# A change to a kernel

A Trainium2 kernel in raw Bass. Each change is traced through the code before it is run; then its result is given, and at the end why.

## The inputs

From the reference program:

~~~python
D_MODEL = 1024
BATCH = 1
SEQ = 512
DEPTH = 1
CHUNK = 64
MIX_WIDTH = D_MODEL
POOL_WIDTH = MIX_WIDTH // 2
POOL_WINDOWS = (2, 4, 8, 16)
POOL_GROUPS = len(POOL_WINDOWS)
POOL_GROUP_DIM = POOL_WIDTH // POOL_GROUPS
ATTN_WIDTH = MIX_WIDTH - POOL_WIDTH
HEAD_DIM = 64
N_Q_HEADS = ATTN_WIDTH // HEAD_DIM
N_KV_HEADS = 2
GQA_GROUP = N_Q_HEADS // N_KV_HEADS
KV_WIDTH = N_KV_HEADS * HEAD_DIM
WINDOW = 128
WINDOW_CHUNKS = max(1, int(round(WINDOW / CHUNK)))
IN_WIDTH = POOL_WIDTH + ATTN_WIDTH + 2 * KV_WIDTH
PEER_HEADS = 8
PEER_NKEYS = 128
PEER_EXPERTS = PEER_NKEYS * PEER_NKEYS
PEER_TOPK = 16
PEER_QDIM = 256
PEER_HALF = PEER_QDIM // 2
PEER_TOKEN_BLOCK = 128
PLE_DIM = 256
LN_EPS = 1e-5
DEEPNORM_ALPHA = (2.0 * DEPTH) ** 0.25
DEEPNORM_BETA = (8.0 * DEPTH) ** -0.25
kernel_name = "hybrid_pool_swa_peer_deepnorm"
_drawn_inputs = setup_inputs
def setup_inputs(seed: int = 0) -> dict:
    key = jax.random.key(seed)
    ks = jax.random.split(key, 24)
    f32 = jnp.float32
    D = D_MODEL
    nrm = lambda k, shape, sc: jax.random.normal(k, shape, f32) * sc
    return {
        "x": nrm(ks[0], (BATCH, SEQ, D), 1.0),
        "p": nrm(ks[1], (DEPTH, BATCH, SEQ, PLE_DIM), 1.0),
        "ln_in_g": 1.0 + nrm(ks[2], (D,), 0.02),
        "ln_in_b": nrm(ks[3], (D,), 0.02),
        "w_in": nrm(ks[4], (DEPTH, D, IN_WIDTH), D ** -0.5),
        "pool_w": nrm(ks[5], (DEPTH, POOL_GROUPS, POOL_GROUP_DIM, POOL_GROUP_DIM), POOL_GROUP_DIM ** -0.5),
        "pool_scale": 1.0 + nrm(ks[6], (DEPTH, POOL_WIDTH), 0.02),
        "attn_sinks": nrm(ks[7], (DEPTH, N_Q_HEADS), 0.5),
        "w_o": nrm(ks[8], (DEPTH, MIX_WIDTH, D), MIX_WIDTH ** -0.5 * DEEPNORM_BETA),
        "ln1_g": 1.0 + nrm(ks[9], (DEPTH, D), 0.02),
        "ln1_b": nrm(ks[10], (DEPTH, D), 0.02),
        "peer_wq": nrm(ks[11], (DEPTH, D, PEER_HEADS * PEER_QDIM), D ** -0.5),
        "peer_subkeys": nrm(ks[12], (DEPTH, PEER_HEADS, 2, PEER_NKEYS, PEER_HALF), PEER_HALF ** -0.5),
        "peer_u": nrm(ks[13], (DEPTH, PEER_EXPERTS, D), D ** -0.5),
        "peer_v": nrm(ks[14], (DEPTH, PEER_EXPERTS, D), DEEPNORM_BETA),
        "ple_w": nrm(ks[15], (DEPTH, PLE_DIM, D), PLE_DIM ** -0.5 * DEEPNORM_BETA),
        "ple_gate_w": nrm(ks[16], (DEPTH, D, D), D ** -0.5),
        "ple_gate_b": nrm(ks[17], (DEPTH, D), 0.01),
        "ln2_g": 1.0 + nrm(ks[18], (DEPTH, D), 0.02),
        "ln2_b": nrm(ks[19], (DEPTH, D), 0.02),
    }
def setup_inputs(seed=0):
    import zlib
    import numpy as np
    out = dict(_drawn_inputs(seed))
    spreads = {}
    factors = {'pool_scale': 2.742,
     'attn_sinks': 18.644,
     'ple_gate_b': 57.938,
     'ln2_g': 8.472,
     'ln2_b': 8.285}
    for name, (base, spread) in spreads.items():
        noise = np.random.default_rng([zlib.crc32(name.encode()), seed]).standard_normal(out[name].shape)
        drawn = base * np.exp(spread * noise) if base else spread * noise
        out[name] = __import__('jax').numpy.asarray(drawn.astype(out[name].dtype))
    for name, factor in factors.items():
        out[name] = (out[name] * factor).astype(out[name].dtype)
    return out
~~~

## The kernel

This version passes the check below. Parts that the changes do not touch are left out, as marked.

~~~python
from contextlib import ExitStack
import numpy as np
import concourse.bass as bass
from concourse import mybir
F32 = mybir.dt.float32
F16 = mybir.dt.float16
U32 = mybir.dt.uint32
ALU = mybir.AluOpType
ACT = mybir.ActivationFunctionType
AX = mybir.AxisListType
P = 128
D = 1024
T = 512
TT = T // P
ND = TT - 1
TD = ND * P
KD = D // P
HALF = 512
CHUNK = 64
HD = 64
NCH = T // CHUNK
# ... lines 22 to 25 left out
HEADS = 8
K = 16
NKEY = 128
# ... lines 29 to 37 left out
RING = 4
# ... lines 39 to 58 left out
T_ALL = T_LATE + N_LATE
# ... lines 60 to 81 left out
def norm_order(stage):
    return FINAL_ORDER if stage == 2 else range(TT)
def turn_bank(stage, i):
    return i % 4 if stage else (0, 1, 2, 3, 5, 6, 7, 0)[i]
def norm_batch(stage, i):
    return i // 2 if stage == 0 else 2 + TT * (stage - 1) + i
# ... lines 88 to 110 left out
def at_least(eng, sem, value):
    if isinstance(value, int) and value <= 0:
        return
    eng.wait_ge(sem, value)
def layer(nc, tiles, u_rows, v_rows, x, ple_in, ple_w, norms, gate_b, small, pool_w, subkeys, alibi, ident, iota_oh, iota_k,
          out):
    gelu_dram = nc.dram_tensor("gelu_scratch", [STORED, P, VG, TD], F32, kind="Internal").ap()
    gates_dram = nc.dram_tensor("gates_scratch", [GCH, P, P, TOK], F32, kind="Internal").ap()
    with ExitStack() as ctx:
# ... lines 120 to 123 left out
        bank = ctx.enter_context(nc.psum_tensor("bank", [P, 8, HALF], F32))
        raw = sb("raw", [P, RING, D])
        cut = sb("cut", [P, RING, 2, D], F16)
        hn = sb("hn", [P, TT, D])
# ... lines 128 to 146 left out
        ident_sb = sb("ident_sb", [P, P])
# ... lines 148 to 163 left out
        kT = part([CHUNK + T])
        vT = part([CHUNK + T])
# ... lines 166 to 173 left out
        probs = part([2, TT, P])
# ... lines 175 to 184 left out
        queries = part([2, T])
        subkeys_sb = part([2 * HEADS, NKEY])
        replaced = part([2 * TT, NKEY])
        sums = part([TT, N_CAND])
# ... lines 189 to 200 left out
        picked = part([3, TT, HEADS * K])
# ... lines 202 to 238 left out
        def halves_of(t):
            return cut_end[t.n - T_END] if isinstance(t.n, int) and t.n >= T_END else cut[:, t.slot]
        def free_slot(eng, t):
            if not (isinstance(t.n, int) and t.n >= T_END):
                at_least(eng, tile_used, t.n - RING + 1)
        def weight_halves(i, slot):
            end = N_BOTH + N_LATE - RING
            return weight_end[:, i - end] if isinstance(i, int) and i >= end else weight_cut[:, slot]
# ... lines 247 to 255 left out
        centred_first = sem("centred_first")
# ... lines 257 to 290 left out
        def _(sp):
            def load(t):
                at_least(sp, lo_cut, t.plus(1 - RING).n)
                src = tiles[t.n] if isinstance(t.n, int) else tiles[bass.ds(t.n, 1)].rearrange("a p n -> (a p) n")
                sp.dma_start(raw[:, t.slot, :], src).then_inc(tile_in[t.slot], 16)
            def store_gelu(group, slot, expert):
                sp.wait_ge(columns_out, N_IN + N_Q + 1 + expert)
                dst = gelu_dram[group, :, slot, :] if isinstance(group, int) else \
                    gelu_dram[bass.ds(group, 1), :, slot, :].rearrange("a p t -> (a p) t")
                sp.dma_start(dst, gelu_out[:, slot, :]).then_inc(gelu_stored[slot], 16)
            def load_gates(group, first, parity):
                at_least(sp, weight_done, VG * (group - 1))
                sp.dma_start(gates_in[:, parity],
                             gates_dram[:, :, bass.ds(first, VG), :].rearrange("c p e t -> p c e t")
                             ).then_inc(gates_loaded[parity], 16)
            def load_gelu(group, parity):
                src = gelu_dram[group] if isinstance(group, int) else \
                    gelu_dram[bass.ds(group, 1)].rearrange("a p e t -> (a p) e t")
                sp.dma_start(gelu_in[:, parity], src).then_inc(gelu_loaded[parity], 16)
            def load_norms(stage):
                at_least(sp, norm_done, TT * stage)
                sp.dma_start(norm_rows[:], norms[stage].partition_broadcast(P)).then_inc(norms_in, 16)
            for t in range(TT):
                sp.dma_start(hn[:, t, :], x[t * P:(t + 1) * P, :]).then_inc(x_in[t], 16)
            sp.dma_start(ident_sb[:], ident).then_inc(ident_in, 16)
# ... lines 316 to 333 left out
            sp.dma_start(subkeys_sb, subkeys).then_inc(subkeys_in, 16)
# ... lines 335 to 346 left out
            def store_gates(chunk, s, target):
                sp.wait_ge(gates_out, target)
                dst = gates_dram[chunk] if isinstance(chunk, int) else \
                    gates_dram[bass.ds(chunk, 1)].rearrange("a p n t -> (a p) n t")
                sp.dma_start(dst, gate_chunk[:, s]).then_inc(gates_stored[s], 16)
            def build_gates(it):
                for s in range(2):
                    for j in range(4):
# ... lines 355 to 359 left out
                        if j == 1 and s == 0 and not (isinstance(it, int) and it == 0):
# ... lines 361 to 375 left out
            def both(e):
                for p in range(8):
                    t = Tile(T_BOTH + 2 + 16 * e + 2 * p) if isinstance(e, int) else Tile(T_BOTH + 2 + 2 * p, 16, e)
# ... lines 379 to 381 left out
                    if p % 4 == 2:
                        s = p // 4
                        if isinstance(e, int) and e == EIGHTS - 1:
# ... lines 385 to 397 left out
            def late(e):
                fixed = isinstance(e, int)
# ... lines 400 to 416 left out
            def store_rows(t, cols):
                sp.dma_start(out[t * P:(t + 1) * P, cols], hn[:, t, cols]).then_inc(stored, 16)
            sp.wait_ge(final_done, 1)
            store_rows(ND, slice(0, D))
            sp.wait_ge(pool_final, 1)
            store_rows(0, slice(0, D))
            for i, (t, cols) in enumerate(((1, slice(0, D)), (ND - 1, slice(0, HALF)), (ND - 1, slice(HALF, D)))):
                sp.wait_ge(final_done, 2 + i)
                store_rows(t, cols)
            sp.wait_ge(stored, 16 * (TT + 1))
        @block.gpsimd
        def _(pool):
            own = Tally(pool, pool_own)
            def add_b(stage):
                for i in POOL_ADDS[stage]:
                    pool.wait_ge(centred, TT - 2 + i + 1)
                    at_least(pool, norm_done, TT * stage + i)
                    rows_t = hn[:, norm_order(stage)[i], :]
                    nc.gpsimd.tensor_tensor(rows_t, rows_t, norm_rows[:, 1, :], ALU.add).then_inc(norm_done, 1)
            for k in LOWS_BY_POOL:
                pool.wait_ge(turned_hi, k + 1)
                nc.gpsimd.tensor_tensor(hT[:, 1, k, :], x_turned[:, k, :], hT[:, 0, k, :],
                                        ALU.subtract).then_inc(first_lo_by_pool, 1)
            pool.wait_ge(norms_in, 16)
            pool.wait_ge(turned_lo, len(LOWS_BY_DVE))
            for t in range(TT):
                nc.gpsimd.tensor_tensor(hn[:, t, :], hn[:, t, :], norm_rows[:, 0, :], ALU.mult).then_inc(rows_scaled, 1)
                pool.wait_ge(rows_scaled, t + 1)
                nc.gpsimd.tensor_tensor(hn[:, t, :], hn[:, t, :], norm_rows[:, 1, :], ALU.add).then_inc(norm_done, 1)
            pool.wait_ge(pads_zero, 3)
            pool.wait_ge(consts_in, 16 * 2)
            for g in range(GROUPS):
                pool.wait_ge(columns_out, IN_SBUF[f"u{g}"])
                u = pool_u[:, g, :]
                cur, start, step, bufs = u, 0, 1, [pool_a, pool_b]
                while step < WINDOWS[g]:
                    start += step
                    nxt = bufs[0]
                    bufs.reverse()
                    own.link(nc.gpsimd.tensor_tensor(nxt[:, start:], cur[:, start:],
                                                     cur[:, start - step:PAD + T - step], ALU.add))
                    cur, step = nxt, 2 * step
                own.mark(nc.gpsimd.tensor_tensor(pool_d[:, g, 0:PAD], cur[:, PAD:2 * PAD], inv_count[:, g, :],
                                                 ALU.mult))
                own.mark(nc.gpsimd.tensor_scalar(pool_d[:, g, PAD:], cur[:, 2 * PAD:], 1.0 / WINDOWS[g], None,
                                                 ALU.mult))
                own.settle()
                nc.gpsimd.tensor_tensor(pool_d[:, g, :], pool_d[:, g, :], u[:, PAD:],
                                        ALU.subtract).then_inc(pool_d_done, 1)
            add_b(1)
            pool.wait_ge(lo_cut, POOL_FIRST)
            with pool.Fori(0, POOL_TILES // 4) as it:
                for j in range(4):
                    t = Tile(POOL_FIRST + j, 4, it)
                    pool.wait_ge(hi_cut, t.n + 1)
                    pool.wait_ge(tile_used, t.n - RING + 1)
                    nc.gpsimd.tensor_tensor(cut[:, t.slot, 1, :], raw[:, t.slot, :], cut[:, t.slot, 0, :],
                                            ALU.subtract).then_inc(lo_cut, 1)
            pool.wait_ge(ids_done, 1)
            for kind, table in ((0, u_rows), (1, v_rows)):
                for i in range(HK):
                    if kind == 0 and i == 4:
                        pool.wait_ge(ple_added, ND)
                        pool.wait_ge(gated, TT)
                    at_least(pool, rows_used, HK * kind + i - ROW_RING + 1)
                    nc.gpsimd.indirect_dma_start(
                        expert_rows[i % ROW_RING], None, table,
                        bass.IndirectOffsetOnAxis(ap=expert_id[:, i:i + 1], axis=0)
                    ).then_inc(rows_in[i % ROW_RING], 16)
            pool.wait_ge(norms_in, 16 * 3)
            pool.wait_ge(centred, TT * 2 - 2)
            own.link(nc.gpsimd.tensor_tensor(hn[:, 0, :], hn[:, 0, :], norm_rows[:, 0, :], ALU.mult))
            nc.gpsimd.tensor_tensor(hn[:, 0, :], hn[:, 0, :], norm_rows[:, 1, :], ALU.add).then_inc(pool_final, 1)
            pool.wait_ge(centred, TT * 2 - 1)
            nc.gpsimd.tensor_tensor(hn[:, 1, :], hn[:, 1, :], norm_rows[:, 0, :], ALU.mult).then_inc(pool_final, 1)
        @block.tensor
        def _(pe):
            def ple_products(first):
                for b in (first, first + 1):
                    at_least(pe, ple_out, b - 1)
                    for k in range(2):
                        mm = nc.tensor.matmul(bank[:, 4 + b % 2, :], ple_in_sb[:, k, (b // 2) * P:(b // 2 + 1) * P],
                                              ple_w_sb[:, k, (b % 2) * HALF:(b % 2 + 1) * HALF],
                                              start=(k == 0), stop=(k == 1))
                    mm.then_inc(ple_prod, 1)
            def turn(stage, mine=range(2 * TT)):
                for i in mine:
                    t, kh = i // 2, i % 2
                    pe.wait_ge(norm_done, TT * stage + t + 1)
                    if stage:
                        pe.wait_ge(turned_hi, KD * stage + i - 3)
                        pe.wait_ge(turned_lo, len(LOWS_BY_DVE) + i - 3)
                    for k in range(4):
                        last = nc.tensor.transpose(bank[:, turn_bank(stage, i), k * P:(k + 1) * P],
                                                   hn[:, t, (4 * kh + k) * P:(4 * kh + k + 1) * P], ident_sb[:])
                    last.then_inc(turned, 1)
            def turn_columns():
                def turn_one(t, k):
                    return nc.tensor.transpose(bank[:, turn_bank(0, k), t * P:(t + 1) * P],
                                               hn[:, t, k * P:(k + 1) * P], ident_sb[:])
                for t in range(2):
                    pe.wait_ge(centred_first, t + 1)
                    for k in range(KD - 1):
                        turn_one(t, k)
                pe.wait_ge(centred, 2)
                for k in range(KD):
                    if k == KD - 1:
                        pe.wait_ge(gained_by_dve, 1)
                        turn_one(0, k)
                        turn_one(1, k)
                    turn_one(2, k)
                    turn_one(3, k).then_inc(turned, 1)
            def first_columns():
                dst = bank[:, 4, :]
                w = [[cut[:, Tile(0).slot, half, k * P:(k + 1) * P] for k in range(KD)] for half in range(2)]
                pe.wait_ge(lo_cut, 1)
                for k in range(KD):
                    pe.wait_ge(turned_hi, k + 1)
                    nc.tensor.matmul(dst, w[0][k], hT[:, 0, k, :], start=(k == 0), stop=False)
                    nc.tensor.matmul(dst, w[1][k], hT[:, 0, k, :], start=False, stop=False)
                for k in range(KD):
                    if k in LOWS_BY_DVE:
                        pe.wait_ge(turned_lo, LOWS_BY_DVE.index(k) + 1)
                    else:
                        pe.wait_ge(first_lo_by_pool, LOWS_BY_POOL.index(k) + 1)
                    last = nc.tensor.matmul(dst, w[0][k], hT[:, 1, k, :], start=False, stop=(k == KD - 1))
                last.then_inc(tile_used, 1)
            def second_columns():
                dst = bank[:, 5, :]
                w = [[cut[:, Tile(1).slot, half, k * P:(k + 1) * P] for k in range(KD)] for half in range(2)]
                pe.wait_ge(hi_cut, 2)
                for k in range(KD):
                    nc.tensor.matmul(dst, w[0][k], hT[:, 0, k, :], start=(k == 0), stop=False)
                    nc.tensor.matmul(dst, w[0][k], hT[:, 1, k, :], start=False, stop=False)
                pe.wait_ge(lo_cut, 2)
                for k in range(KD):
                    last = nc.tensor.matmul(dst, w[1][k], hT[:, 0, k, :], start=False, stop=(k == KD - 1))
                last.then_inc(tile_used, 1)
            def columns(t, index, parity, width=T, first_bank=4):
                pe.wait_ge(lo_cut, t.n + 1)
                at_least(pe, columns_out, index - 1)
                for k in range(KD):
                    w = [cut[:, t.slot, part_, k * P:(k + 1) * P] for part_ in range(2)]
                    dst = bank[:, first_bank + parity, 0:width]
                    nc.tensor.matmul(dst, w[0], hT[:, 0, k, 0:width], start=(k == 0), stop=False)
                    nc.tensor.matmul(dst, w[0], hT[:, 1, k, 0:width], start=False, stop=False)
                    last = nc.tensor.matmul(dst, w[1], hT[:, 0, k, 0:width], start=False, stop=(k == KD - 1))
                last.then_inc(tile_used, 1)
            def tokens(t, lhs, first, last_tile, count=None, token_tiles=TT, order=None):
                pe.wait_ge(lo_cut, t.n + 1)
                order = range(token_tiles) if order is None else order
                for tt in order:
                    for step, (a, b) in enumerate(((0, 0), (0, 1), (1, 0))):
                        for h in range(2):
                            mm = nc.tensor.matmul(bank[:, 2 * tt + h, :], lhs(a)[:, tt * P:(tt + 1) * P],
                                                  cut[:, t.slot, b, h * HALF:(h + 1) * HALF],
                                                  start=(first and step == 0), stop=(last_tile and step == 2))
                    if count is not None and tt != order[-1]:
                        mm.then_inc(count, 1)
                mm.then_inc(tile_used, 1)
            def tokens_in_turn(run, lhs, count, token_tiles):
                for tt in range(token_tiles):
                    for i, t in enumerate(run):
                        if tt == 0:
                            pe.wait_ge(lo_cut, t.n + 1)
                        for step, (a, b) in enumerate(((0, 0), (0, 1), (1, 0))):
                            for h in range(2):
                                mm = nc.tensor.matmul(bank[:, 2 * tt + h, :], lhs(i, a)[:, tt * P:(tt + 1) * P],
                                                      cut[:, t.slot, b, h * HALF:(h + 1) * HALF],
                                                      start=False, stop=(i == len(run) - 1 and step == 2))
                        if tt == token_tiles - 1:
                            mm.then_inc(tile_used, 1)
                        elif i == len(run) - 1:
                            mm.then_inc(count, 1)
            def values():
                pe.wait_ge(columns_out, 2)
                for c in range(NCH):
                    last = nc.tensor.transpose(bank[:, 6 + c // 4, (c % 4) * P:(c % 4 + 1) * P],
                                               vT[:, c * CHUNK:c * CHUNK + P], ident_sb[:])
                last.then_inc(v_turned, 1)
            def attn_scores(j):
                pe.wait_ge(columns_out, IN_SBUF[f"q{j}"])
                at_least(pe, s_out, 2 * j)
                for n in range(2 * NCH):
                    kv, c = n % 2, n // 2 ^ n % 2
                    r = slice(kv * HD, (kv + 1) * HD)
                    mm = nc.tensor.matmul(
                        bank[(c % 2) * CHUNK:(c % 2 + 1) * CHUNK, kv, (c // 2) * P:(c // 2 + 1) * P],
                        qT[r, j, c * CHUNK:(c + 1) * CHUNK], kT[r, c * CHUNK:c * CHUNK + P],
                        start=True, stop=True, skip_group_check=True)
                    if n >= 2 * NCH - 2:
                        mm.then_inc(s_done, 1)
            def turn_probs(m, pooled=0):
                pe.wait_ge(probs_done, m + 1)
                at_least(pe, probs_T_done, m - 1)
                at_least(pe, y_lo, pooled)
                for t in range(TT):
                    last = nc.tensor.transpose(bank[:, 2 + m % 2, t * P:(t + 1) * P], probs[:, m % 2, t, :],
                                               ident_sb[:])
                last.then_inc(probs_turned, 1)
            def attend(j):
                pe.wait_ge(probs_T_done, 2 * j + 2)
                pe.wait_ge(v_band_done, 2)
                at_least(pe, o_lo, j - 1)
                for n in range(2 * NCH):
                    kv, c = n % 2, n // 2
                    r = slice(kv * HD, (kv + 1) * HD)
                    mm = nc.tensor.matmul(bank[r, 6 + j % 2, c * CHUNK:(c + 1) * CHUNK], v_band[:, c, r],
                                          probs_T[:, kv, c * CHUNK:(c + 1) * CHUNK],
                                          start=True, stop=True, skip_group_check=True)
                    if n >= 2 * NCH - 2:
                        mm.then_inc(pv_done, 1)
            def pool_product(g, turned_m):
                pe.wait_ge(pool_d_done, g + 1)
                pe.wait_ge(probs_T_done, turned_m)
                at_least(pe, y_lo, g - 1)
                nc.tensor.matmul(bank[:, 2 + g % 2, :], pool_w_sb[:, g, :], pool_d[:, g, :],
                                 start=True, stop=True).then_inc(pool_prod, 1)
            pe.wait_ge(ident_in, 16)
            turn_columns()
            first_columns()
            second_columns()
            pe.wait_ge(pads_zero, 3)
            pe.wait_ge(consts_in, 16 * 2)
            pe.wait_ge(small_in, 16)
            columns(Tile(2), 2, 0)
            values()
            attn_scores(0)
            columns(Tile(3), 3, 1)
            columns(Tile(4), 4, 0)
            turn_probs(0)
            attn_scores(1)
            columns(Tile(5), 5, 1)
            turn_probs(1)
            columns(Tile(6), 6, 0)
            attend(0)
            turn_probs(2)
            attn_scores(2)
            columns(Tile(7), 7, 1)
            pool_product(0, 3)
            turn_probs(3)
            columns(Tile(8), 8, 0)
            attend(1)
            pool_product(1, 4)
            turn_probs(4, 1)
            attn_scores(3)
            columns(Tile(9), 9, 1)
            pool_product(2, 5)
            turn_probs(5, 2)
            def mix(k, tt):
                t = Tile(T_O + k)
                pe.wait_ge(lo_cut, t.n + 1)
                pe.wait_ge(o_lo, k + 1)
                if k == 0:
                    pe.wait_ge(*((s_out, 8), (y_lo, GROUPS), (columns_out, N_IN), (o_lo, PAIRS))[tt])
                for step, (a, b) in enumerate(((0, 0), (0, 1), (1, 0))):
                    for h in range(2):
                        mm = nc.tensor.matmul(bank[:, 2 * tt + h, :], mixT[:, a, k, tt * P:(tt + 1) * P],
                                              cut[:, t.slot, b, h * HALF:(h + 1) * HALF],
                                              start=(k == 0 and step == 0), stop=False)
                if tt == 1:
                    mm.then_inc(tile_used, 1)
            attend(2)
            turn_probs(6, 3)
            mix(0, 2)
            mix(1, 2)
            mix(0, 0)
            turn_probs(7)
            mix(1, 0)
            attend(3)
            pool_product(3, 8)
            for tt in (3, 1):
                for k in range(2):
                    mix(k, tt)
            for k in range(2, KD - RING):
                tokens(Tile(T_O + k), lambda a, k=k: mixT[:, a, k, :], False, False)
            tokens_in_turn([Tile(T_Q - RING + i) for i in range(RING)],
                           lambda i, a: mixT[:, a, KD - RING + i, :], mix_done, TT)
            pe.wait_ge(ple_loaded, 32)
            pe.wait_ge(resid_done, 6)
            ple_products(0)
            turn(1, range(4))
            ple_products(2)
            turn(1, range(4, 6))
            ple_products(4)
            turn(1, range(6, 8))
            ple_products(6)
            pe.wait_ge(turned_lo, len(LOWS_BY_DVE) + KD)
            pe.wait_ge(ple_out, 7)
            pe.wait_ge(subkeys_in, 16)
            def key_scores(hp, j, index):
                pe.wait_ge(columns_out, index + 1)
                at_least(pe, scores_out, hp - 1)
                for n in range(2 * TT):
                    t, half = n // 2, n % 2
                    tokens_now = slice(t * P + half * CHUNK, t * P + (half + 1) * CHUNK)
                    last = nc.tensor.matmul(bank[half * CHUNK:(half + 1) * CHUNK, 6 + j % 2, t * P:(t + 1) * P],
                                            queries[:, j % 2, tokens_now],
                                            subkeys_sb[:, hp, :] if isinstance(hp, int) else
                                            subkeys_sb[:, bass.ds(hp, 1), :].rearrange("p a n -> p (a n)"),
                                            start=True, stop=True, skip_group_check=True)
                last.then_inc(scores_done, 1)
            def retrieve(it):
                for j in range(4):
                    if isinstance(it, int) and it == 0 and j == 1:
                        pe.wait_ge(ple_out, 8)
                    columns(Tile(T_Q + j, 4, it), N_IN + 4 * it + j, j % 2)
                    if j:
                        key_scores(4 * it + j - 1, j - 1, N_IN + 4 * it + j - 1)
                key_scores(4 * it + 3, 3, N_IN + 4 * it + 3)
            retrieve(0)
            for it in range(1, N_Q // 4):
                retrieve(it)
            pe.wait_ge(columns_out, N_IN + N_Q)
            pe.wait_ge(scores_out, N_Q)
            for k in range(KD):
                tokens(Tile(T_G + k), lambda a, k=k: hT[:, a, k, :], k == 0, k == KD - 1,
                       gate_prod if k == KD - 1 else None, order=GATE_ORDER if k == KD - 1 else None)
            pe.wait_ge(gate_lin, 2)
            u_index = N_IN + N_Q
            with pe.Fori(0, U_TOPK // 4) as it:
                for j in range(4):
                    columns(Tile(T_U + j, 4, it), u_index + 4 * it + j, j % 2, TD, 6)
            for j in range(U_SOFTMAX):
                columns(Tile(T_U + U_TOPK + j), u_index + U_TOPK + j, j % 2, TD, 6)
            pe.wait_ge(gates_done, 1)
            pe.wait_ge(gate_lin, 8)
            for w in range(3):
                for t in range(ND):
                    last = nc.tensor.transpose(bank[:, w, t * P:(t + 1) * P], picked[:, w, t, :], ident_sb[:])
                last.then_inc(rows_turned, 1)
            def gate_products(q, b):
                if isinstance(q, int) and q == 0:
                    pe.wait_ge(rows_idx, 2)
                    pe.wait_ge(rows_done, 1)
                pe.wait_ge(onehot_done, q + 1)
                for four in range(4):
                    at_least(pe, gates_out, 4 * q + four - 3)
                    for u in range(4):
                        t = 4 * four + u
                        dst = bank[:, four, u * P:(u + 1) * P]
                        nc.tensor.matmul(dst, onehot[:, b, t, :], onehot_parts[:, b, 0, t, :],
                                         start=True, stop=False, skip_group_check=True)
                        mm = nc.tensor.matmul(dst, onehot[:, b, t, :], onehot_parts[:, b, 1, t, :],
                                              start=False, stop=True, skip_group_check=True)
                    mm.then_inc(gates_prod, 1)
            def build_gates(it):
                for s in range(2):
                    for j in range(4):
                        c = U_TOPK + U_SOFTMAX + 4 * s + j
                        columns(Tile(T_U + c, 8, it), u_index + c + 8 * it, j % 2, TD, 6)
                        if j % 2:
                            gate_products(4 * it + 2 * s + j // 2, j // 2)
            build_gates(0)
            with pe.Fori(1, U_GATES // 8) as it:
                build_gates(it)
            for c in range(U_EARLY - U_KEPT, U_EARLY):
                columns(Tile(T_U + c), u_index + c, c % 2, TD, 6)
            u_index += U_EARLY
            for i in range(2):
                columns(Tile(T_BOTH + i), u_index + i, i % 2, TD, 6)
            pe.wait_ge(gates_out, TD // 4)
            def both(e):
                for p in range(8):
                    t = Tile(T_BOTH + 2 + 16 * e + 2 * p) if isinstance(e, int) else Tile(T_BOTH + 2 + 2 * p, 16, e)
                    i = 8 * e + p
                    if t.c < T_LATE - 2:
                        columns(t, u_index + i + 2, p % 2, TD, 6)
                        t = t.plus(1)
                    else:
                        t = Tile(T_LATE + i - N_BOTH)
                    pe.wait_ge(weight_lo, i + 1)
                    tokens(t, lambda a, p=p: weight_cut[:, p % RING, a, :], isinstance(i, int) and i == 0, False,
                           None, ND)
            both(0)
            with pe.Fori(1, EIGHTS - 1) as e:
                both(e)
            both(EIGHTS - 1)
            def late(e):
                fixed = isinstance(e, int)
                for v in range(8):
                    t = Tile(T_LATE + 8 * e + v) if fixed else Tile(T_LATE + v, 8, e)
                    pe.wait_ge(weight_lo, N_BOTH + 8 * e + v + 1)
                    tokens(t, lambda a, v=v: weight_cut[:, v % RING, a, :], False, False, None, ND)
            with pe.Fori(0, N_LATE // 8 - 1) as e:
                late(e)
            last = [Tile(T_ALL - 2 * RING + i) for i in range(2 * RING)]
            first_weight = N_BOTH + N_LATE - 2 * RING
            def last_products(i, tt, pieces):
                for step, (a, b) in enumerate(((0, 0), (0, 1), (1, 0))):
                    for into, first, count in pieces:
                        mm = nc.tensor.matmul(bank[:, into, 0:count],
                                              weight_halves(first_weight + i, i % RING)[:, a, tt * P:(tt + 1) * P],
                                              halves_of(last[i])[:, b, first:first + count],
                                              start=(into == 2 * ND and i == 0 and step == 0),
                                              stop=(i == 2 * RING - 1 and step == 2))
                return mm
            def both_halves(tt):
                return ((2 * tt, 0, HALF), (2 * tt + 1, HALF, HALF))
            for group in (range(RING), range(RING, 2 * RING)):
                for i in group:
                    pe.wait_ge(lo_cut, last[i].n + 1)
                    pe.wait_ge(weight_lo, first_weight + i + 1)
                    mm = last_products(i, 0, both_halves(0))
                if i == 2 * RING - 1:
                    mm.then_inc(experts_done, 1)
                for i in group:
                    mm = last_products(i, 1, both_halves(1))
            mm.then_inc(experts_done, 1)
            for piece in LAST_PIECES:
                for i in range(2 * RING):
                    mm = last_products(i, ND - 1, (piece,))
                mm.then_inc(experts_done, 1)
        @block.scalar
        def _(act):
# ... lines 832 to 847 left out
            def turn_hi(stage, mine=range(2 * TT)):
                for i in mine:
                    t, kh = i // 2, i % 2
                    act.wait_ge(turned, KD * stage + i + 1)
                    nc.scalar.activation(hT[:, 0, 4 * kh:4 * kh + 4, t * P:(t + 1) * P],
                                         bank[:, turn_bank(stage, i), :].rearrange("p (k t) -> p k t", k=4), ACT.Copy,
                                         scale=S_ACT).then_inc(turned_hi, 1)
            def take(n, dst):
                act.wait_ge(tile_used, n + 1)
                nc.scalar.activation(dst, bank[:, 4 + n % 2, :], ACT.Copy,
                                     scale=1 / (S_W * S_ACT)).then_inc(columns_out, 1)
            def exponentials(m):
                act.wait_ge(max_done, m + 1)
                for t in range(TT):
                    nc.scalar.activation(probs[:, m % 2, t, :], probs[:, m % 2, t, :], ACT.Exp,
# ... lines 863 to 874 left out
            def first_root(batch):
                cols = slice(2 * batch, 2 * batch + 2)
                act.wait_ge(stats_done, batch + 1)
                nc.scalar.activation(std[:, cols], variance[:, cols], ACT.Sqrt).then_inc(rstd_done, 1)
            def first_centre(t):
                act.wait_ge(shift_done, 1 + t // 2)
                nc.scalar.activation(hn[:, t, :], hn[:, t, :], ACT.Identity, bias=shift[:, t:t + 1],
# ... lines 882 to 885 left out
            def mix_scale(t):
                act.wait_ge(shift_done, norm_batch(1, t) + 1)
                nc.scalar.activation(hn[:, t, :], hn[:, t, :], ACT.Copy, scale=rstd[:, t:t + 1]).then_inc(centred, 1)
# ... lines 889 to 893 left out
            def gain(k):
                act.wait_ge(turned, k + 1)
                nc.scalar.activation(x_turned[:, k, :], bank[:, turn_bank(0, k), :], ACT.Identity,
# ... lines 897 to 925 left out
            take(0, kT[:, CHUNK:])
            split_hi(Tile(3))
            take(1, vT[:, CHUNK:])
# ... lines 929 to 990 left out
            def take_scores(hp, j):
                act.wait_ge(scores_done, hp + 1)
                dst = scores[:, hp, :] if isinstance(hp, int) else \
                    scores[:, bass.ds(hp, 1), :].rearrange("p a n -> p (a n)")
                nc.scalar.activation(dst, bank[:, 6 + j % 2, :], ACT.Copy).then_inc(scores_out, 1)
            def retrieve(it):
                for j in range(4):
# ... lines 998 to 1001 left out
                    nc.scalar.activation(queries[:, j % 2, :], bank[:, 4 + j % 2, :], ACT.Copy,
# ... lines 1003 to 1019 left out
            def gelu(t, slot, group=None, used=None, kept=None):
                act.wait_ge(tile_used, t.n + 1)
                dst = gelu_out[:, slot, :]
                if kept is not None:
                    dst = gelu_kept[:, kept, :]
# ... lines 1025 to 1028 left out
                nc.scalar.activation(dst, bank[:, 6 + slot % 2, 0:TD], ACT.Gelu,
# ... lines 1030 to 1038 left out
            for j in range(U_SOFTMAX):
                t = Tile(T_U + U_TOPK + j)
                split_hi(t.plus(SPLIT_AHEAD))
                if j == 1:
                    act.wait_ge(gate_shift, 1)
                    nc.scalar.activation(picked[:, 2], picked[:, 2], ACT.Exp).then_inc(gate_exp, 1)
# ... lines 1045 to 1053 left out
            def stage(q, b):
                at_least(act, onehot_done, q - 1)
                nc.scalar.activation(staged[:, b],
                                     rows[:, :, bass.ds(BATCH * q, BATCH)].unsqueeze(3).to_broadcast([P, 4, BATCH, 2]),
# ... lines 1058 to 1067 left out
            def build_gates(it, last=False):
                for s in range(2):
                    for j in range(4):
# ... lines 1071 to 1074 left out
                        if j % 2 == 0 and not (last and s == 1 and j == 2):
                            stage(4 * it + 2 * s + j // 2 + 1, 1 - j // 2)
# ... lines 1077 to 1100 left out
            def v_tile(i):
                if isinstance(i, int) and i >= N_BOTH - 2:
                    return T_LATE + i - N_BOTH
                return T_BOTH + 3 + 2 * i
            def both(e):
                for p in range(8):
                    t = Tile(T_BOTH + 2 + 16 * e + 2 * p) if isinstance(e, int) else Tile(T_BOTH + 2 + 2 * p, 16, e)
                    i = 8 * e + p
                    no_use = isinstance(i, int) and i + 1 < RING
# ... lines 1110 to 1116 left out
                    if isinstance(i, int) and i + 2 < VG:
# ... lines 1118 to 1128 left out
            def late(e, end=False):
                fixed = isinstance(e, int)
# ... lines 1131 to 1142 left out
            def final_normal(i):
                t = norm_order(2)[i]
                act.wait_ge(shift_done, norm_batch(2, 0) + i)
                nc.scalar.activation(hn[:, t, :], hn[:, t, :], ACT.Identity, bias=shift[:, t:t + 1],
# ... lines 1147 to 1155 left out
        def _(dve):
# ... lines 1157 to 1169 left out
            def turn_lo(stage):
                for i in range(2 * TT):
                    t, kh = i // 2, i % 2
                    dve.wait_ge(turned_hi, KD * stage + i + 1)
                    nc.vector.scalar_tensor_tensor(
                        out=hT[:, 1, 4 * kh:4 * kh + 4, t * P:(t + 1) * P],
                        in0=bank[:, turn_bank(stage, i), :].rearrange("p (k t) -> p k t", k=4), scalar=S_ACT,
                        in1=hT[:, 0, 4 * kh:4 * kh + 4, t * P:(t + 1) * P], op0=ALU.mult,
                        op1=ALU.subtract).then_inc(turned_lo, 1)
            def row_stats(t):
                for h in range(2):
                    own.mark(nc.vector.bn_stats(stats[:, t, 6 * h:6 * h + 6], hn[:, t, h * HALF:(h + 1) * HALF]))
            def first_moments(batch):
                cols = slice(2 * batch, 2 * batch + 2)
# ... lines 1184 to 1188 left out
            def first_newton(batch):
                cols = slice(2 * batch, 2 * batch + 2)
# ... lines 1191 to 1199 left out
            def mix_norm(t):
# ... lines 1201 to 1205 left out
                own.mark(nc.vector.scalar_tensor_tensor(out=hn[:, t, :], in0=hn[:, t, :], scalar=moments[:, t, 0:1],
# ... lines 1207 to 1212 left out
            def mask_and_max(m):
                dve.wait_ge(s_done, m + 1)
                at_least(dve, probs_turned, m - 1)
                buf = probs[:, m % 2]
# ... lines 1217 to 1221 left out
                own.link(nc.vector.memset(buf[0:CHUNK, 0, 0:CHUNK], NEG))
# ... lines 1223 to 1225 left out
            def normalise(m):
# ... lines 1227 to 1230 left out
                nc.vector.tensor_tensor(probs[:, m % 2], probs[:, m % 2],
# ... lines 1232 to 1243 left out
            nc.vector.memset(kT[:, 0:CHUNK], 0.0).then_inc(pads_zero, 1)
            nc.vector.memset(vT[:, 0:CHUNK], 0.0).then_inc(pads_zero, 1)
# ... lines 1246 to 1256 left out
            nc.vector.tensor_scalar(hn[:, ND, :], hn[:, ND, :], rstd[:, ND:TT], shift[:, ND:TT], ALU.mult,
# ... lines 1258 to 1262 left out
            def gain(k):
                dve.wait_ge(turned, k + 1)
                nc.vector.tensor_scalar(x_turned[:, k, :], bank[:, turn_bank(0, k), :], gain_scaled[:, 0, k:k + 1],
# ... lines 1266 to 1322 left out
            for t in range(TT):
# ... lines 1324 to 1328 left out
                for h in range(2):
                    rows_b = hn[:, t, h * HALF:(h + 1) * HALF]
# ... lines 1331 to 1338 left out
            nc.vector.scalar_tensor_tensor(out=hn[:, TT - 1, :], in0=hn[:, TT - 1, :], scalar=rstd[:, TT - 1:TT],
# ... lines 1340 to 1376 left out
            def pick(head):
# ... lines 1378 to 1400 left out
                for p in range(2):
                    r = slice(TT * p, TT * (p + 1))
                    own.mark(nc.vector.tensor_tensor(picked[:, p, :, K * head:K * (head + 1)], hit[:, r, 0:K],
                                                     hit[:, r, K:2 * K], ALU.add))
                own.mark(nc.vector.tensor_copy(picked[:, 2, :, K * head:K * (head + 1)], sum_v))
# ... lines 1406 to 1417 left out
            e_view = picked[:, 2].rearrange("p t (h k) -> p (t h) k", k=K)
# ... lines 1419 to 1421 left out
            own.link(nc.vector.scalar_tensor_tensor(out=expert_f[:], in0=picked[:, 0, ND, :], scalar=float(NKEY),
                                                    in1=picked[:, 1, ND, :], op0=ALU.mult, op1=ALU.add))
# ... lines 1424 to 1454 left out
            for tt in range(ND):
                nc.vector.tensor_tensor(hn[:, tt, :], hn[:, tt, :],
# ... lines 1457 to 1467 left out
            def dot(j, g_round):
# ... lines 1469 to 1472 left out
                nc.vector.tensor_tensor_reduce(slot, slot, hn[:, ND, :], 1.0, 0.0, ALU.mult, ALU.add,
                                               dots_now[:, j:j + 1]).then_inc(rows_used, 1)
            def keep_dots(first, count):
                dve.wait_ge(rows_used, first + count)
                own.link(nc.vector.tensor_copy(dots[:, bass.ds(first, count)], dots_now[:, 0:count]))
# ... lines 1478 to 1529 left out
            def make_late(e, q):
                parity, rounds = (q // 4) % 2, e + q // 8
                if isinstance(e, int) and 8 * e + q >= N_LATE - U_KEPT:
# ... lines 1533 to 1541 left out
            def weights_now(first, count):
                dve.wait_ge(rows_used, HK + first)
                own.link(nc.vector.tensor_copy(sparse_w_now[:, 0:count], sparse_w[:, bass.ds(first, count)]))
# ... lines 1545 to 1555 left out
            def both(e, step, steps, light=0):
# ... lines 1557 to 1559 left out
                for p in range(8):
                    t = Tile(T_BOTH + 2 + 16 * e + 2 * p) if isinstance(e, int) else Tile(T_BOTH + 2 + 2 * p, 16, e)
# ... lines 1562 to 1606 left out
            own.link(nc.vector.scalar_tensor_tensor(out=sparse_w[:], in0=dots[:], scalar=1 / ALPHA,
                                                    in1=picked[:, 2, ND, :], op0=ALU.mult, op1=ALU.mult))
# ... lines 1609 to 1612 left out
            def final_sparse():
                dve.wait_ge(rows_used, 2 * HK)
                nc.vector.tensor_tensor(hn[:, ND, :], hn[:, ND, :], sparse_sum, ALU.add).then_inc(final_sum, 2)
            def final_half(t, h):
                rows_b = hn[:, t, h * HALF:(h + 1) * HALF]
# ... lines 1618 to 1620 left out
            def final_stats(i, h):
                t = norm_order(2)[i]
                dve.wait_ge(final_sum, 2 * i + h + 1)
                own.mark(nc.vector.bn_stats(stats[:, t, 6 * h:6 * h + 6], hn[:, t, h * HALF:(h + 1) * HALF]))
# ... lines 1625 to 1640 left out
            def final_gain(i, cols):
                t = norm_order(2)[i]
                dve.wait_ge(norms_in, 16 * 3)
                nc.vector.scalar_tensor_tensor(out=hn[:, t, cols], in0=hn[:, t, cols], scalar=moments[:, t, 0:1],
                                               in1=norm_rows[:, 0, cols], op0=ALU.subtract,
                                               op1=ALU.mult).then_inc(final_scaled, 1)
            def final_bias(i, cols, ready):
                t = norm_order(2)[i]
                dve.wait_ge(final_scaled, ready)
                nc.vector.scalar_tensor_tensor(out=hn[:, t, cols], in0=hn[:, t, cols], scalar=rstd[:, t:t + 1],
                                               in1=norm_rows[:, 1, cols], op0=ALU.mult,
                                               op1=ALU.add).then_inc(final_done, 1)
            def late(e):
                fixed = isinstance(e, int)
# ... lines 1655 to 1657 left out
                halves = (slice(0, HALF), slice(HALF, D))
                for v in range(8):
# ... lines 1660 to 1669 left out
                    if end and v == 7:
                        final_bias(0, slice(0, D), 2)
# ... lines 1672 to 1693 left out
            for n, (into, begin, count) in enumerate(LAST_PIECES):
                dve.wait_ge(experts_done, 3 + n)
                evicted = HALF if n < 2 else count
                sums_n = hn[:, ND - 1, begin:begin + evicted]
# ... lines 1698 to 1701 left out
                own.mark(nc.vector.bn_stats(last_stats[:, 6 * n:6 * n + 6], hn[:, ND - 1, begin:begin + count]))
                if n == 0:
                    dve.wait_ge(pool_final, 2)
                    nc.vector.tensor_tensor(hn[:, 1, :], hn[:, 1, :], norm_rows[:, 1, :],
                                            ALU.add).then_inc(final_done, 1)
            halves = (slice(0, HALF), slice(HALF, D))
# ... lines 1708 to 1710 left out
def _tables():
    q, k = np.arange(CHUNK)[:, None], np.arange(P)[None, :] - CHUNK
# ... lines 1713 to 1720 left out
    return alibi, counts, np.eye(P, dtype=np.float32), onehot, keys
# ... lines 1722 to 1743 left out
    tiles = np.concatenate([by_columns(w_in, N_IN), by_rows(w_o), by_columns(a(peer_wq)[0], N_Q),
                            by_rows(a(ple_gate_w)[0]), u[:U_EARLY + 2], turns, v[-2:], v[:U_EARLY]])
# ... lines 1746 to 1750 left out
        "tiles": c(tiles),
# ... lines 1752 to 1774 left out
~~~

## The check

Each version is built for the chip and then run in the instruction-level simulator with its race detector on. The run must end, and the outputs must be finite and agree with the reference within bounds. A version can fail by a data race, a semaphore race, a deadlock, NaN or inf, wrong values, a read of memory that it has not written, or a refusal by the build. The simulator fills memory that was never written with NaN and refuses most reads of bytes that still belong to an earlier tile. The race detector takes semaphore waits and drains, with what follows from them, as order. Queue order serves between TensorE's matmuls and transposes, except in the row-tile case below; on another engine it does not order a compute instruction's write after an earlier compute instruction's read, whatever the distance. It also counts as data races, when nothing orders them, two engines on one PSUM bank and 32-partition quadrant, reads included; two matmuls from different row tiles of one tiling mode into one bank and quadrant; and two Pool instructions in which different Q7 cores both read or both write the same 16 partitions, the cores being counted from each operand's start partition. A wait on an engine's compute instruction covers its earlier compute instructions. Most reads of SBUF or PSUM bytes last written under another tensor's name are refused, padding included.

## Change 1, to the kernel above

~~~diff
--- before.py
+++ after.py
@@ -491,6 +491,11 @@
             nc.gpsimd.tensor_tensor(hn[:, 1, :], hn[:, 1, :], norm_rows[:, 0, :], ALU.mult).then_inc(pool_final, 1)
         @block.tensor
         def _(pe):
+            def transposed(dst, rows_now):
+                for half in range(2):
+                    piece = slice(half * CHUNK, (half + 1) * CHUNK)
+                    mm = nc.tensor.transpose(dst[:, piece], rows_now[piece, :], ident_sb[piece, piece])
+                return mm
             def ple_products(first):
                 for b in (first, first + 1):
                     at_least(pe, ple_out, b - 1)
@@ -507,13 +512,12 @@
                         pe.wait_ge(turned_hi, KD * stage + i - 3)
                         pe.wait_ge(turned_lo, len(LOWS_BY_DVE) + i - 3)
                     for k in range(4):
-                        last = nc.tensor.transpose(bank[:, turn_bank(stage, i), k * P:(k + 1) * P],
-                                                   hn[:, t, (4 * kh + k) * P:(4 * kh + k + 1) * P], ident_sb[:])
+                        last = transposed(bank[:, turn_bank(stage, i), k * P:(k + 1) * P],
+                                          hn[:, t, (4 * kh + k) * P:(4 * kh + k + 1) * P])
                     last.then_inc(turned, 1)
             def turn_columns():
                 def turn_one(t, k):
-                    return nc.tensor.transpose(bank[:, turn_bank(0, k), t * P:(t + 1) * P],
-                                               hn[:, t, k * P:(k + 1) * P], ident_sb[:])
+                    return transposed(bank[:, turn_bank(0, k), t * P:(t + 1) * P], hn[:, t, k * P:(k + 1) * P])
                 for t in range(2):
                     pe.wait_ge(centred_first, t + 1)
                     for k in range(KD - 1):
@@ -591,8 +595,8 @@
             def values():
                 pe.wait_ge(columns_out, 2)
                 for c in range(NCH):
-                    last = nc.tensor.transpose(bank[:, 6 + c // 4, (c % 4) * P:(c % 4 + 1) * P],
-                                               vT[:, c * CHUNK:c * CHUNK + P], ident_sb[:])
+                    last = transposed(bank[:, 6 + c // 4, (c % 4) * P:(c % 4 + 1) * P],
+                                      vT[:, c * CHUNK:c * CHUNK + P])
                 last.then_inc(v_turned, 1)
             def attn_scores(j):
                 pe.wait_ge(columns_out, IN_SBUF[f"q{j}"])
@@ -611,8 +615,7 @@
                 at_least(pe, probs_T_done, m - 1)
                 at_least(pe, y_lo, pooled)
                 for t in range(TT):
-                    last = nc.tensor.transpose(bank[:, 2 + m % 2, t * P:(t + 1) * P], probs[:, m % 2, t, :],
-                                               ident_sb[:])
+                    last = transposed(bank[:, 2 + m % 2, t * P:(t + 1) * P], probs[:, m % 2, t, :])
                 last.then_inc(probs_turned, 1)
             def attend(j):
                 pe.wait_ge(probs_T_done, 2 * j + 2)
@@ -743,7 +746,7 @@
             pe.wait_ge(gate_lin, 8)
             for w in range(3):
                 for t in range(ND):
-                    last = nc.tensor.transpose(bank[:, w, t * P:(t + 1) * P], picked[:, w, t, :], ident_sb[:])
+                    last = transposed(bank[:, w, t * P:(t + 1) * P], picked[:, w, t, :])
                 last.then_inc(rows_turned, 1)
             def gate_products(q, b):
                 if isinstance(q, int) and q == 0:
~~~

### Trace

1. The hunks in order.
   - Hunk 1 adds the helper `transposed(dst, rows_now)`. It loops over `half` in 0, 1 with `piece` = 0:64, then 64:128. Each trip transposes `rows_now[piece, :]` against `ident_sb[piece, piece]` into `dst[:, piece]`, and the second instruction is returned.
   - Hunk 2 puts the helper in `turn` (stage 1, banks i % 4) and in `turn_one` (stage 0, banks 0, 1, 2, 3, 5, 6, 7, 0). Semaphore `turned` is affected.
   - Hunk 3 puts it in `values` (banks 6 and 7, `v_turned`).
   - Hunk 4 puts it in `turn_probs` (banks 2 and 3, `probs_turned`).
   - Hunk 5 puts it in the `picked` turn (banks 0 to 2, `rows_turned`).

2. Shapes come first. For `turn_one(0, 0)`, `dst` is `bank[:, 0, 0:128]` and `rows_now` is `hn[:, 0, 0:128]`.
   - Half 0 reads partitions 0 to 63, [64, 128], with the identity block [0:64, 0:64]. The output is in.T @ identity, [128, 64], in columns 0 to 63.
   - Half 1 reads partitions 64 to 127 with `ident_sb[64:128, 64:128]`, which is again a 64 by 64 identity. Its output goes to columns 64 to 127.
   - Column 64+r of the result receives row 64+r of the source, so the arithmetic equals the old 128 by 128 transpose.
   - Both operands of half 1 start at partition 64, so they agree with each other, and 64 is one of the allowed tile starts.

3. Is the identity complete before it is used? `pe.wait_ge(ident_in, 16)` stands before `turn_columns()`, and the whole `ident_sb` is loaded by one DMA. The slice [64:128, 64:128] is covered by that wait. No uninitialised bytes arise here.

4. Does the second half disturb the first through the bank's written bits? A transpose that starts its group clears bits over the bank but not data, and the two halves address disjoint columns with no accumulation. Each value is stored once, so data survive as they did between the four old transposes sharing a bank.

5. Do the counts still mean the same? `turn_one(3, k).then_inc(turned, 1)` attaches to the returned second half, one increment per k, 8 in all. `last.then_inc(...)` in `turn`, `values`, `turn_probs` and the `picked` loop also lands once per group on the last-issued piece. `turned`, `v_turned`, `probs_turned` and `rows_turned` keep their totals. No waiter starves on these counts.

6. Which part of the array does each piece use? The contraction dimension is the partition span of the operands. Before the change it was 128, the full array height, so only one row tile existed. Now it is 64.
   - Half 0 sits in the row tile at row 0.
   - Half 1 sits in the row tile at row 64, because the row position follows from the operands' start partition.
   - Both produce 128 output columns of the array, so both write PSUM partitions 0 to 127, all four quadrants. They share one tiling mode, 64 rows by 128 columns.

7. Do the two pieces share a bank? In the first call, half 0 writes bank 0, fp32 columns 0 to 63, and half 1 writes bank 0, fp32 columns 64 to 127. A bank holds 512 fp32 columns, so `dst` never leaves one bank. Disjoint columns do not separate them: the Trainium skill's PSUM page states that different row tiles may not access one bank at the same time and that software must synchronise them. It reports the collision error for two TensorE writes from different row tiles of one mode into one bank and quadrant at four or more columns per matmul. Here there are 64 columns each.

8. Could anything order the two? Queue order is the only candidate. The helper body holds only the two `nc.tensor.transpose` calls, with no `wait_ge` and no increment between them. The TensorE page says tiles with distinct row groups run concurrently with starts about 4 ns apart. They complete in program order, but their writes overlap in time. The check likewise excludes queue order across row tiles. The pair is unordered.

9. Does a wait between calls help? In `turn_columns`, `pe.wait_ge(centred_first, 1)` precedes the first 7 calls and the next wait comes at t = 1. That wait orders PE after the centring, not half 1 after half 0. A middle trip, `turn_one(0, 3)` into bank 3, has the same shape. On the last trip, k = 7, bank 0 receives halves for t = 0, 1, 2 and 3 in alternation, eight writes with no wait among them.

10. Contrast with the unchanged `attn_scores`, which also uses 64-row contractions. There `r` depends on `kv`, and the destination is `bank[..., kv, ...]`, so row tile 0 writes bank 0 and row tile 64 writes bank 1. The two row tiles are kept in different banks. The new helper makes no such separation: its bank is fixed by `dst` and both row tiles go there.

11. Remaining sites, briefly.
    - `values` for c = 0 writes bank 6 from `vT[0:64, 0:128]` and `vT[64:128, 0:128]`, the same conflict.
    - `turn_probs(0)` does it in bank 2, `turn(1, ...)` in banks 0 to 3, and the `picked` loop in banks 0, 1 and 2.
    - Partitions of `vT`, `probs` and `picked` all reach 128, so no slice is out of bounds.

12. Is a build refusal nearer? The output dtype is fp32 and the source is fp32. The source has 64 partitions against a 64 by 64 identity, and the destination is [128, 64] starting at partition 0. No printed rule is broken, and 64-row operands at partition 64 already occur in `attn_scores`.

13. Weighing: values, counts and reads all close. The one fault found is the row-tile conflict inside every `transposed` call, first met in `turn_one(0, 0)` on bank 0, all quadrants. It does not depend on a lucky schedule, since nothing lies between the two instructions. The forecast is a data race reported as a PSUM conflict between two matmuls of different row tiles.

Verdict before the run: it fails with a data race (chance of passing: 4 in 100).

### Result

The version failed with a data race.

~~~text
PsumBankConflict: PSUM bank conflict (core 0): PE WRITE(bank) and the earlier PE WRITE(bank) both use PSUM bank 0, partitions 0-31, and nothing orders them: the earlier instruction is PE instruction #1 and engine PE is only synchronized with PE instructions through #0. PSUM collision: two Tensor Engine matmuls from different row tiles (stationary operands at SBUF partitions 0 and 64, tiling mode 64x128) write the same PSUM bank quadrant (partitions 0-127 and 0-127) without ordering. The PE array runs different row tiles of one tiling mode concurrently; on trn2 this is NRT error 1004 (PSUM_COLLISION) at 4 or more fp32 columns per matmul and silently wrong sums at 1-2 columns.
Prior Instruction I-2045 :  PE Matmult wait:S[centred_first]>=1 out=[dt.float32@bank_set:[[4096, 128], [1, 64]]] in=[dt.float32@ident_sb_set:[[128, 64], [1, 64]], dt.float32@hn_set:[[4096, 64], [1, 128]]] start_tensor_calc=True stop_tensor_calc=True is_transpose=True tile_size=(64, 128) tile_position=(0, 0) 
Current Instruction I-2046 :  PE Matmult out=[dt.float32@bank_set+64:[[4096, 128], [1, 64]]] in=[dt.float32@ident_sb_set+8256:[[128, 64], [1, 64]], dt.float32@hn_set+262144:[[4096, 64], [1, 128]]] start_tensor_calc=True stop_tensor_calc=True is_transpose=True tile_size=(64, 128) tile_position=(64, 0) 
~~~

## Trying a fix

Steps 6 to 8 found it: PE instruction #1 and its successor are the two halves of `turn_one(0, 0)`, at positions (0, 0) and (64, 0) of mode 64x128, both writing bank 0. A repair must keep both halves in one row tile.

~~~diff
--- before.py
+++ after.py
@@ -495,5 +495,5 @@
                 for half in range(2):
                     piece = slice(half * CHUNK, (half + 1) * CHUNK)
-                    mm = nc.tensor.transpose(dst[:, piece], rows_now[piece, :], ident_sb[piece, piece])
+                    mm = nc.tensor.transpose(dst[piece, :], rows_now[:, piece], ident_sb[:])
                 return mm
             def ple_products(first):
~~~

Each half now contracts all 128 partitions and writes 64 output partitions, so the halves become column tiles on disjoint quadrants. `key_scores` already pairs such 64-partition outputs in one bank. Values and increments stay the same: column r of the source still lands on partition r. All five call sites use this helper. The remaining risk is a shape rule for transposes with 64 source columns, or a hidden later fault; both look small. Chance of passing: 93 in 100.

The patched version was refused by the build.

~~~text
DOES NOT COMPILE: (Matmult: I-2046)Source Kernel "kernel:"File "kernel.py",line 497 [INTERNAL_ERROR] [NCC_IBIR151] PSUM partition on transpose matrix multiplication outputs must be 0, got partition 64 instead!
[cut]
~~~

### A second try, on top of the first

The cause of the first try stood, but its patch fell short: the build refuses the cure before any run could test it. NCC_IBIR151 wants a transpose output at PSUM partition 0, and `dst[piece, :]` puts the second half, I-2046, at partition 64. The message is cut. Transpose halves must therefore be row halves, whose outputs start at partition 0, and two row tiles of one tiling mode in one bank and quadrant need a completion wait or an explicit drain between them. A new semaphore supplies the wait: the first half of each call raises it, the second half waits. Reversing the half order on every other call lets neighbouring calls meet on the same row tile, so the second half keeps only its caller's increment. Mending the helper mends all five sites.

~~~diff
--- before.py
+++ after.py
@@ -255,4 +255,5 @@
         shift_done, centred, rows_scaled = sem("shift_done"), sem("centred"), sem("rows_scaled")
         centred_first = sem("centred_first")
+        half_turned = sem("half_turned")
         turned, turned_hi, turned_lo = sem("turned"), sem("turned_hi"), sem("turned_lo")
         gained_by_dve, gained_by_act = sem("gained_by_dve"), sem("gained_by_act")
@@ -492,8 +493,15 @@
         @block.tensor
         def _(pe):
+            first_halves = []
             def transposed(dst, rows_now):
-                for half in range(2):
+                halves = (1, 0) if len(first_halves) % 2 else (0, 1)
+                for half in halves:
                     piece = slice(half * CHUNK, (half + 1) * CHUNK)
-                    mm = nc.tensor.transpose(dst[piece, :], rows_now[:, piece], ident_sb[:])
+                    if half == halves[1]:
+                        pe.wait_ge(half_turned, len(first_halves))
+                    mm = nc.tensor.transpose(dst[:, piece], rows_now[piece, :], ident_sb[piece, piece])
+                    if half == halves[0]:
+                        mm.then_inc(half_turned, 1)
+                        first_halves.append(half)
                 return mm
             def ple_products(first):
~~~

Row halves already built in the first failing version. Each second half now waits for its call's first half, and that wait covers earlier TensorE work; a call's first half shares its row tile with the preceding second half. The 113 increments are made and awaited on one engine, each after the previous wait, so no deadlock or semaphore race follows. The risks are one more semaphore and a fault hidden behind the first, such as a clash with another tiling mode. Chance of passing: 86 in 100.

The patched version passed the check.

The pass confirms that row halves build and that the semaphore orders them; the patched version was not run on a chip. It cures the fault and gives up the overlap of the two halves. The first try's "must keep both halves in one row tile" is too strong: two row tiles may share a bank with a completion wait between them. No run tested the reversed half order alone. No other place needs mending.

## Why change 1 failed

Two TensorE writes from different row tiles of one tiling mode into one PSUM bank and quadrant need a wait or a drain that orders them; queue order does not serve there. The check gives that rule, and the Trainium skill's PSUM page gives its hardware side. Before the change, each transpose spanned all 128 rows, so queue order was enough.

A chip would be harmed: the page measured error 1004 at four or more fp32 columns per matmul, and each piece has 64. This kernel on a chip was not run.

The trace in hindsight. The forecast was right, and by the real cause. Steps 6 to 8 decided it, and step 13 also named the first pair, which the message confirms. Step 11's claim that "Partitions of `vT`, `probs` and `picked` all reach 128" rests on the left-out definition of `part`. The first result settles step 12's doubt: the build accepted the 64-row transposes, and the simulator reached the second one. The conflicts listed in step 11 follow from the same rule, but no run failed at them; the patched version orders them all through the helper.

To carry over. When a change splits a TensorE matmul or transpose along the contraction partitions, or brings such pieces into one bank, work out the row tile of each piece from its start partition. Then check whether pieces from different row tiles of one tiling mode write one PSUM bank and quadrant with no wait or drain that orders them, even at disjoint columns.
